# A change to a kernel

A Trainium2 kernel in Tile. Each change is traced through the code before it is run; then its result is given, and at the end why.

## The inputs

From the reference program:

~~~python
D_MODEL = 1024
BATCH = 1
SEQ = 256
DEPTH = 4
N_MIXERS = 4
PLE_DIM = 256
HEAD_DIM = 64
N_HEADS = D_MODEL // HEAD_DIM
ROPE_THETA = 10000.0
NORM_EPS = 1e-6
Q_BLOCK = 128
LRU_WIDTH = D_MODEL
LRU_BLOCKS = N_HEADS
LRU_BLOCK_DIM = LRU_WIDTH // LRU_BLOCKS
CONV_WIDTH = 4
RGLRU_C = 8.0
DIL_PATTERNS = ((128, 1), (512, 4), (2048, 16))
DIFF_HEADS = D_MODEL // (2 * HEAD_DIM)
DIFF_SUBLN_EPS = 1e-5
FFN_HIDDEN = -(-(8 * D_MODEL) // (3 * 256)) * 256
N_A = (DEPTH + 3) // 4
N_B = (DEPTH + 2) // 4
N_C = (DEPTH + 1) // 4
N_D = DEPTH // 4
kernel_name = 'hybrid_interleaved_rglru_dilated_stickbreak_diffattn'
~~~

The reference program's inputs, by name, type and shape:

~~~text
x: float32 [1, 256, 1024]
p: float32 [4, 1, 256, 256]
positions: int32 [1, 256]
ln_mix_pre: float32 [4, 1024]
ln_mix_post: float32 [4, 1024]
ln_ffn_pre: float32 [4, 1024]
ln_ffn_post: float32 [4, 1024]
ln_ple: float32 [4, 1024]
w_ffn_in: float32 [4, 1024, 5632]
w_ffn_out: float32 [4, 2816, 1024]
w_ple_gate: float32 [4, 1024, 1024]
b_ple_gate: float32 [4, 1024]
w_ple_proj: float32 [4, 256, 1024]
a_w_in: float32 [1, 1024, 2048]
a_conv_w: float32 [1, 4, 1024]
a_conv_b: float32 [1, 1024]
a_gate_r_w: float32 [1, 16, 64, 64]
a_gate_r_b: float32 [1, 1024]
a_gate_i_w: float32 [1, 16, 64, 64]
a_gate_i_b: float32 [1, 1024]
a_lambda: float32 [1, 1024]
a_w_out: float32 [1, 1024, 1024]
b_w_qkv: float32 [1, 1024, 3072]
b_w_out: float32 [1, 1024, 1024]
c_w_qkv: float32 [1, 1024, 3072]
c_w_out: float32 [1, 1024, 1024]
d_w_qkv: float32 [1, 1024, 3072]
d_lambda_q1: float32 [1, 64]
d_lambda_k1: float32 [1, 64]
d_lambda_q2: float32 [1, 64]
d_lambda_k2: float32 [1, 64]
d_subln: float32 [1, 128]
d_w_out: float32 [1, 1024, 1024]
~~~

## The kernel

This version passes the check below. Parts that the changes do not touch are left out, as marked.

~~~python
import math
from contextlib import ExitStack
import numpy as np
import concourse.bass as bass
import concourse.tile as tile
from concourse import mybir
from concourse.masks import make_identity
F32 = mybir.dt.float32
F32R = mybir.dt.float32r
BF16 = mybir.dt.bfloat16
I32 = mybir.dt.int32
AF = mybir.ActivationFunctionType
ALU = mybir.AluOpType
PSUM = bass.MemoryType.PSUM
P = 128
T = 256
D = 1024
KT = D // P
HID = 2816
NCH = HID // 256
DEPTH = 4
EPS = 1e-6
SUB_EPS = 1e-5
BIG = 1.0e30
LAM_INIT = 0.8 - 0.6 * math.exp(-0.3 * 3)
LAG = 12
HOLD = 9
LOOK = 2
RING = 9
RAWRING = 3
TLATE = 1
PIECES = ((0, 256), (256, 512), (512, 1024))
D_T, D_S, D_P, D_V, D_N = 2, 1, 3, 1, 2
C_DIL, C_CAUS, C_STICK, C_INV, C_LEN = 0, 256, 512, 640, 672
E_RANGE = 0.25
def exp_poly():
    n = 4
    nodes = -E_RANGE / 2 + E_RANGE / 2 * np.cos((2 * np.arange(n) + 1) * np.pi / (2 * n))
    return [float(c) for c in np.linalg.solve(np.vander(nodes, n, increasing=True), np.expm1(nodes) / nodes)]
E_POLY = exp_poly()
def shape_constants():
# ... lines 42 to 45 left out
    cnt = (d <= 128).astype(int) + (d % 4 == 0) + (d % 16 == 0)
    cnt = np.where(d >= 0, cnt, 0)
    c[:, C_DIL:C_DIL + T] = np.where(cnt > 0, -np.log(np.maximum(cnt, 1)), BIG)
    c[:, C_CAUS:C_CAUS + T] = np.where(d >= 0, 0.0, BIG)
    jj = np.arange(P)[None, :]
    c[:, C_STICK:C_STICK + P] = np.where(jj < i, 0.0, -BIG)
    inv = np.float32(10000.0) ** (-np.arange(0, 64, 2, dtype=np.float32) / np.float32(64))
    c[:, C_INV:C_INV + 32] = inv.astype(np.float32)[None, :]
    return c
class Weights:
    def __init__(self, nc, raw_pool, split_pool):
        self.nc, self.raw_pool, self.split_pool = nc, raw_pool, split_pool
        self.chunks = []
        self.raw = {}
        self.units = {}
        self.nraw = 0
        self.nunit = 0
    def add(self, *dmas):
        self.chunks.append(dmas)
    def add_cols(self, w, cols, ktiles=KT):
        wv = w.rearrange("(k p) n -> p k n", p=P)
        for k0 in range(0, ktiles, 4):
            pieces = []
            off = 0
            for (c0, n) in cols:
                pieces.append((off, n, wv[:, k0:k0 + 4, c0:c0 + n]))
                off += n
            self.add("cols", pieces)
    def add_rows(self, w, k0):
        self.add("rows", w[k0 * P:(k0 + 2) * P, :].rearrange("(k p) n -> p k n", p=P))
    def add_rows_n(self, w, k0):
        self.add("rows_n", w[k0 * P:(k0 + 2) * P, :].rearrange("(k p) n -> p k n", p=P))
    def load(self, upto):
        while self.nraw <= upto and self.nraw < len(self.chunks):
            kind, what = self.chunks[self.nraw]
            r = self.raw_pool.tile([P, 4, 512], F32, tag="raw", name=f"raw{self.nraw}")
            if kind == "cols":
                for off, n, ap in what:
                    self.nc.sync.dma_start(out=r[:, :, off:off + n], in_=ap)
            elif kind == "rows":
                self.nc.sync.dma_start(out=r.rearrange("p (k c) n -> p k (c n)", k=2), in_=what)
            else:
                for c in range(2):
                    self.nc.sync.dma_start(out=r[:, 2 * c:2 * c + 2, :], in_=what[:, :, c * 512:(c + 1) * 512])
            self.raw[self.nraw] = r
            self.nraw += 1
    def load_whole(self):
        kind, what = self.chunks[self.nraw]
        self.raw[self.nraw] = None
        self.nraw += 1
        tiles = []
        for u in range(2):
            t = self.split_pool.tile([P, 2, 512], F32, tag="hi", name=f"whole{self.nunit}")
            for off, n, ap in what:
                self.nc.sync.dma_start(out=t[:, :, off:off + n], in_=ap[:, 2 * u:2 * u + 2, :])
            tiles += [t[:, 0, :], t[:, 1, :]]
            self.nunit += 1
        return tiles
    def ensure(self, slot, look=LOOK):
        last = min(slot // 2 + look, 2 * len(self.chunks) - 1)
        self.load(last // 2 + RAWRING - 1)
        while self.nunit <= last:
            u = self.nunit
            r = self.raw[u // 2][:, 2 * (u % 2):2 * (u % 2) + 2, :]
            hi = self.split_pool.tile([P, 2, 512], F32R, tag="hi", name=f"hi{u}")
            lo = self.split_pool.tile([P, 2, 512], F32R, tag="lo", name=f"lo{u}")
            self.nc.scalar.copy(out=hi, in_=r)
            self.nc.vector.tensor_tensor(out=lo, in0=r, in1=hi, op=ALU.subtract)
            self.units[u] = (hi, lo)
            self.units.pop(u - RING, None)
            self.nunit += 1
    def get(self, slot):
        hi, lo = self.units[slot // 2]
        return hi[:, slot % 2, :], lo[:, slot % 2, :]
def trunk(ctx, tc, a, out):
    nc = tc.nc
    pool = lambda name, bufs, **kw: ctx.enter_context(tc.tile_pool(name=name, bufs=bufs, **kw))
    cp = pool("cp", 1)
    raw_pool = pool("rawp", RAWRING)
    split_pool = pool("splitp", RING)
    gp = pool("gp", 3)
    ap = pool("ap", 1)
    tp_ = pool("tp", 2)
    psY = pool("psY", 4, space=PSUM)
    psU = pool("psU", 2, space=PSUM)
    psT = pool("psT", 2, space=PSUM)
    uid = [0]
    def nm(s):
        uid[0] += 1
        return f"{s}_{uid[0]}"
    def s4():
        return mp.tile([P, 1028], F32, tag="s4", name=nm("s4"), bufs=3)
    def q2():
        return mp.tile([P, 512], F32, tag="q2", name=nm("q2"), bufs=5)
    def tt(h, dt=F32):
        return ap.tile([P, D], dt, tag=f"t{h}", name=nm("t"))
    def junk():
        return ap.tile([P, D], BF16, tag="junk", name=nm("junk"))
    def small(n, dt=F32, tag="sm", bufs=16):
        return tp_.tile([P, n], dt, tag=f"{tag}{n}", name=nm("sm"), bufs=bufs)
    V, A, G, TE = nc.vector, nc.scalar, nc.gpsimd, nc.tensor
    x = [cp.tile([P, D], F32, name=f"x{h}") for h in range(2)]
    for h in range(2):
        nc.sync.dma_start(out=x[h], in_=a["x"][0, h * P:(h + 1) * P, :])
    half_neg = cp.tile([P, 8], F32, name="half_neg")
    G.memset(half_neg, -0.5)
    ident = cp.tile([P, P], F32, name="ident")
    make_identity(nc, ident)
    def gain(ap_row):
        g = gp.tile([P, D], F32, tag="g", name=nm("g"))
        nc.sync.dma_start(out=g, in_=ap_row.partition_broadcast(P))
        return g
    gains = {}
    def get_gain(name, i):
        if (name, i) not in gains:
            gains[(name, i)] = gain(a[name][i])
        return gains[(name, i)]
    W = Weights(nc, raw_pool, split_pool)
    a_w_in = a["a_w_in"][0]
    def add_out(w, kt):
        for k in range(0, kt - 2, 2):
            W.add_rows(w, k)
        W.add_rows_n(w, kt - 2)
    def out_order(kt):
        for k in range(0, kt - 2):
            yield k, 0
            yield k, 1
        for n in range(2):
            yield kt - 2, n
            yield kt - 1, n
# ... lines 176 to 196 left out
    def mm3(o, xh, xl, wh, wl, start, stop):
        TE.matmul(o, lhsT=xh, rhs=wh, start=start, stop=False)
        TE.matmul(o, lhsT=xh, rhs=wl, start=False, stop=False)
        TE.matmul(o, lhsT=xl, rhs=wh, start=False, stop=stop)
    def rsqrt_of(ms, eps, w=1):
        m = small(w)
        if len(ms) == 2:
            V.tensor_scalar(out=m, in0=ms[0], scalar1=ms[1], scalar2=eps, op0=ALU.add, op1=ALU.add)
        else:
            V.tensor_scalar(out=m, in0=ms[0], scalar1=eps, scalar2=None, op0=ALU.add)
        r = small(w)
        G.tensor_tensor(out=r, in0=m, in1=half_neg[:, 0:w], op=ALU.pow)
        return r
    def rstd_of(parts):
        jk = junk()
        ss = [small(1) for _ in parts]
        w = D // len(parts)
        for j, t in enumerate(parts):
            A.activation(out=jk[:, j * w:(j + 1) * w], in_=t, func=AF.Square, scale=1.0 / math.sqrt(D), accum_out=ss[j])
        return rsqrt_of(ss, EPS)
    def split_T(src, hi, lo, nblk, g=None):
        t = psT.tile([P, 512], F32, tag="t", name=nm("t"))
        for b in range(nblk):
            TE.transpose(t[:, b * P:(b + 1) * P], src[:, b * P:(b + 1) * P], ident)
        tv = t[:, 0:nblk * P].rearrange("p (b c) -> p b c", c=P)
        if g is None:
            A.copy(out=hi, in_=tv)
            V.tensor_tensor(out=lo, in0=tv, in1=hi, op=ALU.subtract)
        else:
            for b in range(nblk):
                A.activation(out=hi[:, b, :], in_=tv[:, b, :], func=AF.Copy, scale=g[:, b:b + 1])
            for b in range(nblk):
                V.scalar_tensor_tensor(out=lo[:, b, :], in0=tv[:, b, :], scalar=g[:, b:b + 1], in1=hi[:, b, :],
                                       op0=ALU.mult, op1=ALU.subtract)
    def alloc_hT(h):
        hi = ap.tile([P, KT, P], F32R, tag=f"hThi{h}", name=nm("hThi"))
        lo = ap.tile([P, KT, P], F32R, tag=f"hTlo{h}", name=nm("hTlo"))
        return hi, lo
    def to_hT(h, g=None):
        hi, lo = alloc_hT(h)
        for j in range(2):
            k = slice(4 * j, 4 * j + 4)
            split_T(x[h][:, j * 512:(j + 1) * 512], hi[:, k, :], lo[:, k, :], 4, None if g is None else g[:, k])
        return hi, lo
    def pre(h, which, i):
        hi, lo = to_hT(h, par[:, :, 8 + 4 * which + i])
        return hi, lo, rstd_of([x[h]])
    def post(h, y, g, last=False, t=None):
        r = rstd_of(y)
        t = tt(h) if t is None else t
        for c0, c1 in PIECES:
            s, ys = slice(c0, c1), y[c0 // 512][:, c0 % 512:c0 % 512 + c1 - c0]
            V.scalar_tensor_tensor(out=t[:, s], in0=ys, scalar=r, in1=g[:, s], op0=ALU.mult, op1=ALU.mult)
            V.tensor_tensor(out=x[h][:, s], in0=x[h][:, s], in1=t[:, s], op=ALU.add)
            if last:
                nc.sync.dma_start(out=out[0, h * P:(h + 1) * P, s], in_=x[h][:, s])
    par = cp.tile([P, KT, 16], F32, name="par")
    def parameters(rows, q0):
        pt = psT.tile([P, 512], F32, tag="t", name=nm("pt"))
        for f in range(KT):
            TE.transpose(pt[:, f * 8:(f + 1) * 8], rows[:, f * P:(f + 1) * P], ident[0:8, 0:8])
        V.tensor_copy(out=par[:, :, q0:q0 + 8], in_=pt[:, 0:64].rearrange("p (f q) -> p f q", q=8))
    def rglru_in():
        pre_rows = rg.tile([8, D], F32, tag="e", name="pre_rows")
        nc.sync.dma_start(out=pre_rows[0:4, :], in_=a["ln_mix_pre"])
        nc.sync.dma_start(out=pre_rows[4:8, :], in_=a["ln_ffn_pre"])
        first = W.load_whole() + W.load_whole()
        lru_rows = rg.tile([8, D], F32, tag="ex", name="lru_rows")
        nc.sync.dma_start(out=lru_rows[0:4, :], in_=a["a_conv_w"][0])
        for q, name in ((4, "a_conv_b"), (5, "a_gate_r_b"), (6, "a_gate_i_b"), (7, "a_lambda")):
            nc.sync.dma_start(out=lru_rows[q:q + 1, :], in_=a[name])
        W.load(2)
        bd = []
        for g, name in enumerate(("a_gate_r_w", "a_gate_i_w")):
            t = rg.tile([P, KT, P], F32, name=name)
            G.memset(t, 0.0)
            wv = a[name][0].rearrange("(n two) d e -> two d n e", two=2)
            for e in range(2):
                nc.sync.dma_start(out=t[e * 64:(e + 1) * 64, :, e * 64:(e + 1) * 64], in_=wv[e])
            bd.append(t)
        W.load(4)
        nc.sync.dma_start(out=consts, in_=a["consts"])
        Hhi = ap.tile([P, KT, T], F32R, tag="A", name="Hhi")
        Hlo = ap.tile([P, KT, T], F32R, tag="B", name="Hlo")
        gT = [alloc_hT(h) for h in range(2)]
        parameters(pre_rows, 8)
        H = []
        for h in range(2):
            r = rstd_of([x[h]])
            xg = rg.tile([P, D], F32, tag="xc", name=nm("xg"), bufs=2)
            H.append(tt(h).rearrange("p (k t) -> p k t", k=KT))
            for j in range(2):
                s = slice(j * 512, (j + 1) * 512)
                V.tensor_scalar(out=xg[:, s], in0=x[h][:, s], scalar1=r, scalar2=None, op0=ALU.mult)
                t = (psT if h == 0 else psU).tile([P, 512], F32, tag="tu"[h], name=nm("t"))
                for b in range(4):
                    TE.transpose(t[:, b * P:(b + 1) * P], xg[:, (4 * j + b) * P:(4 * j + b + 1) * P], ident)
                for b in range(4):
                    k = 4 * j + b
# ... lines 296 to 299 left out
        U0 = [psY.tile([P, 2, T], F32, tag="y", name=nm("U")) for _ in range(2)]
# ... lines 301 to 313 left out
        c8 = cp.tile([P, KT], F32, name="c8")
        def product(c):
            U = [psY.tile([P, 2, T], F32, tag="y", name=nm("U")) for _ in range(2)]
# ... lines 317 to 328 left out
        def decay():
# ... lines 330 to 341 left out
            V.tensor_tensor(out=s_, in0=u, in1=den, op=ALU.mult)
            z = sm()
            V.tensor_tensor(out=z, in0=s_, in1=s_, op=ALU.mult)
            q = sm()
            V.tensor_scalar(out=q, in0=z, scalar1=1.0 / 15, scalar2=None, op0=ALU.mult)
            for k in (13, 11, 9, 7, 5, 3):
                V.scalar_tensor_tensor(out=q, in0=q, scalar=1.0 / k, in1=z, op0=ALU.add, op1=ALU.mult)
            V.scalar_tensor_tensor(out=q, in0=q, scalar=1.0, in1=s_, op0=ALU.add, op1=ALU.mult)
            V.tensor_scalar(out=nl, in0=nl, scalar1=0.0, scalar2=-8.0, op0=ALU.max, op1=ALU.mult)
            V.scalar_tensor_tensor(out=c8, in0=q, scalar=-16.0, in1=nl, op0=ALU.mult, op1=ALU.add)
        def recurrence(f0, U):
            four = lambda tag, dt=F32, **kw: rg.tile([P, 4, T], dt, tag=tag, name=nm(tag), **kw)
            xc = four("xc", bufs=2)
            for i in range(4):
                f, Ux = f0 + i, U[i // 2][:, i % 2, :]
                A.activation(out=xc[:, i, :], in_=Ux, func=AF.Identity, bias=par[:, f, 4:5], scale=par[:, f, 3:4])
                for sft in (1, 2, 3):
                    V.scalar_tensor_tensor(out=xc[:, i, sft:T], in0=Ux[:, 0:T - sft], scalar=par[:, f, 3 - sft:4 - sft],
                                           in1=xc[:, i, sft:T], op0=ALU.mult, op1=ALU.add)
            if f0 == 0:
                decay()
            la, ig = four("la"), four("ig")
            for p_ in range(2):
                for gi, gt in ((0, la), (1, ig)):
                    gps = psU.tile([P, 2, T], F32, tag="u", name=nm("gps"))
                    for j in range(2):
                        i = 2 * p_ + j
                        TE.matmul(gps[:, j, :], lhsT=bd[gi][:, f0 + i, :], rhs=xc[:, i, :], start=True, stop=True)
                        A.activation(out=gt[:, i, :], in_=gps[:, j, :], func=AF.Sigmoid, bias=par[:, f0 + i, 5 + gi:6 + gi])
            for i in range(4):
                A.activation(out=la[:, i, :], in_=la[:, i, :], func=AF.Copy, scale=c8[:, f0 + i:f0 + i + 1])
            e, ex, msk = four("e"), four("ex"), four("msk", I32)
            A.activation(out=ex, in_=la, func=AF.Exp)
            V.tensor_scalar(out=e, in0=la, scalar1=E_POLY[3], scalar2=E_POLY[2], op0=ALU.mult, op1=ALU.add)
            V.tensor_tensor(out=e, in0=e, in1=la, op=ALU.mult)
            for c_ in (E_POLY[1], E_POLY[0]):
                V.scalar_tensor_tensor(out=e, in0=e, scalar=c_, in1=la, op0=ALU.add, op1=ALU.mult)
            V.tensor_scalar(out=ex, in0=ex, scalar1=-1.0, scalar2=None, op0=ALU.add)
            V.tensor_scalar(out=msk, in0=la, scalar1=-E_RANGE, scalar2=None, op0=ALU.is_lt)
            V.copy_predicated(e, msk, ex)
            mu = la
            V.scalar_tensor_tensor(out=mu, in0=e, scalar=2.0, in1=e, op0=ALU.add, op1=ALU.mult)
            A.activation(out=mu, in_=mu, func=AF.Sqrt, scale=-1.0)
            A.activation(out=e, in_=e, func=AF.Copy, bias=1.0)
            V.tensor_tensor(out=ig, in0=ig, in1=xc, op=ALU.mult)
            V.tensor_tensor(out=ig, in0=ig, in1=mu, op=ALU.mult)
            hs = xc
            for i in range(4):
                V.tensor_tensor_scan(out=hs[:, i, :], data0=e[:, i, :], data1=ig[:, i, :], initial=0.0, op0=ALU.mult, op1=ALU.add)
            return hs
        def gated(f0, U, hs):
            for j in range(2):
                y2 = rg.tile([P, 2, T], F32, tag="y2", name=nm("y2"), bufs=2)
                A.activation(out=y2, in_=U[j], func=AF.Square, scale=math.sqrt(0.044715))
                V.scalar_tensor_tensor(out=y2, in0=y2, scalar=1.0, in1=U[j], op0=ALU.add, op1=ALU.mult)
                A.activation(out=y2, in_=y2, func=AF.Sigmoid, scale=2.0 * math.sqrt(2.0 / math.pi))
                V.tensor_tensor(out=y2, in0=y2, in1=U[j], op=ALU.mult)
                V.tensor_tensor(out=y2, in0=y2, in1=hs[:, 2 * j:2 * j + 2, :], op=ALU.mult)
                for h in range(2):
                    ghi, glo = gT[h]
                    f = slice(f0 + 2 * j, f0 + 2 * j + 2)
                    yv = y2[:, :, h * P:(h + 1) * P]
                    A.copy(out=ghi[:, f, :], in_=yv)
                    V.tensor_tensor(out=glo[:, f, :], in0=yv, in1=ghi[:, f, :], op=ALU.subtract)
# ... lines 406 to 409 left out
    def rope_tables():
        w2 = 64
        posi = cp.tile([P, 2], I32, name="posi")
        for h in range(2):
            nc.sync.dma_start(out=posi[:, h:h + 1], in_=a["positions"][0, h * P:(h + 1) * P].rearrange("(p o) -> p o", o=1))
        posf = cp.tile([P, 2], F32, name="posf")
# ... lines 416 to 420 left out
        MAGIC = 12582912.0
# ... lines 422 to 437 left out
        def poly(cs):
            q = rt()
            V.tensor_scalar(out=q, in0=z, scalar1=cs[0], scalar2=None, op0=ALU.mult)
            for c in cs[1:]:
                V.scalar_tensor_tensor(out=q, in0=q, scalar=c, in1=z, op0=ALU.add, op1=ALU.mult)
            return q
# ... lines 444 to 448 left out
        cos = cp.tile([P, 2, 64], F32, name="cos")
        sin = cp.tile([P, 2, 64], F32, name="sin")
# ... lines 451 to 457 left out
    def stick_constants():
        ident_b = cp.tile([P, P], BF16, name="ident_b")
        V.tensor_copy(out=ident_b, in_=ident)
        stickm = cp.tile([P, 2, T], BF16, name="stickm")
        V.memset(stickm, 0.0)
        for i in range(2):
            V.tensor_copy(out=stickm[:, i, P:T], in_=consts[:, C_STICK:C_STICK + P])
        zero = cp.tile([P, T], F32, name="zero")
        G.memset(zero, 0.0)
        return ident_b, stickm, zero
    def lambda_const():
# ... lines 469 to 473 left out
        ds_ = cp.tile([P, 2], F32, name="lds")
        V.tensor_reduce(out=ds_, in_=pr, axis=mybir.AxisListType.X, op=ALU.add)
        A.activation(out=ds_, in_=ds_, func=AF.Exp)
        nl = cp.tile([P, 1], F32, name="nlam")
        V.scalar_tensor_tensor(out=nl, in0=ds_[:, 1:2], scalar=-LAM_INIT, in1=ds_[:, 0:1], op0=ALU.add, op1=ALU.subtract)
        sg = cp.tile([P, P], F32, name="subg")
# ... lines 480 to 484 left out
    class Side:
        def __init__(self, h, gen):
            self.h, self.gen, self.wait = h, gen, 0
            sides[h].append(self)
            self.go()
        def go(self):
            try:
                self.wait = next(self.gen)
            except StopIteration:
                sides[self.h].remove(self)
        def finish(self):
            while self in sides[self.h]:
                self.go()
    def tick(h):
        for s in list(sides[h]):
            if s in sides[h]:
                s.wait -= 1
                if s.wait <= 0:
                    s.go()
    def attention(h, i):
        nb = h + 1
        WK = nb * P
# ... lines 507 to 514 left out
        if h == 0:
            shared["kT"] = ap.tile([P, KT, T], F32, tag="A", name=nm("kT"))
            shared["v"] = ap.tile([P, 2, D], F32, tag="B", name=nm("v"))
        kT, v = shared["kT"], shared["v"]
        if i != 2:
            cos, sin = shared["rope"]
            rq = small(1)
            V.tensor_scalar(out=rq, in0=r, scalar1=-0.125, scalar2=None, op0=ALU.mult)
            tabs = []
            for j, t in enumerate((cos, sin)):
                tb = mp.tile([P, 2, 64], F32, tag=f"tab{j}", name=nm("tab"), bufs=2)
                V.tensor_scalar(out=tb[:, 0, :], in0=t[:, h, :], scalar1=rq, scalar2=None, op0=ALU.mult)
                V.tensor_scalar(out=tb[:, 1, :], in0=t[:, h, :], scalar1=r, scalar2=None, op0=ALU.mult)
                tabs.append(tb)
            ct, st = tabs
        oT = {}
        pts = {}
        ls = {}
        def chain(g, u):
            qk = q2()
            if i == 2:
                A.activation(out=qk[:, 0:512], in_=u, func=AF.Copy, scale=r)
            else:
# ... lines 538 to 540 left out
                qv = qk[:, 0:512].rearrange("p (w n d) -> p w n d", w=2, d=64)
                bc = lambda t, lo_, hi_: t[:, :, lo_:hi_].unsqueeze(2).broadcast_to([P, 2, 4, hi_ - lo_])
                V.tensor_tensor(out=av, in0=uv, in1=bc(ct, 0, 64), op=ALU.mult)
                V.tensor_tensor(out=qv[:, :, :, 0:32], in0=uv[:, :, :, 32:64], in1=bc(st, 0, 32), op=ALU.mult)
# ... lines 545 to 547 left out
            t = psT.tile([P, 512], F32, tag="t", name=nm("t"))
            for b in range(4):
                TE.transpose(t[:, b * P:(b + 1) * P], qk[:, b * P:(b + 1) * P], ident)
            qT = mp.tile([P, 2, P], F32, tag="s", name=nm("qT"), bufs=2)
            A.copy(out=qT, in_=t[:, 0:256].rearrange("p (b c) -> p b c", c=P))
            A.copy(out=kT[:, 2 * g:2 * g + 2, h * P:(h + 1) * P], in_=t[:, 256:512].rearrange("p (b c) -> p b c", c=P))
            yield D_S
            S = [psY.tile([P, 512], F32, tag="y", name=nm("S"))[:, 0:2 * WK].rearrange("p (n k) -> p n k", n=2) for _ in range(2)]
            if i == 2:
                ident_b, stickm, zero = shared["stick"]
                for e in range(2):
                    TE.matmul(S[e], lhsT=ident_b, rhs=stickm[:, :, T - WK:T], start=True, stop=False)
            for n in range(4):
                ps = slice((n % 2) * 64, (n % 2) * 64 + 64)
                TE.matmul(S[n % 2][:, n // 2, :], lhsT=qT[ps, n // 2, :], rhs=kT[ps, 2 * g + n // 2, 0:WK],
                          start=(i != 2), stop=(i != 2 or n // 2 == 1))
# ... lines 564 to 577 left out
            else:
# ... lines 579 to 589 left out
                if i == 1:
                    for n in range(4):
                        A.activation(out=pv[:, n, :], in_=pv[:, n, :], func=AF.Copy, scale=rl[:, n:n + 1])
                else:
                    nh = 2
                    c1 = small(2)
                    V.tensor_scalar(out=c1, in0=rl[:, 2:4], scalar1=shared["lam"][0], scalar2=None, op0=ALU.mult)
                    for n in range(2):
                        A.activation(out=pv[:, n, :], in_=pv[:, n, :], func=AF.Copy, scale=rl[:, n:n + 1])
                        V.scalar_tensor_tensor(out=pv[:, n, :], in0=pv[:, 2 + n, :], scalar=c1[:, n:n + 1], in1=pv[:, n, :],
                                               op0=ALU.mult, op1=ALU.add)
            yield D_P
            PT = mp.tile([P, 4 * nb, P], F32, tag=f"G{h}", name=nm("PT"), bufs=2)
            pts[g] = PT
            blocks = [(n, b) for n in range(nh) for b in range(nb)]
            for z in range(0, len(blocks), 4):
                part = blocks[z:z + 4]
                t = psT.tile([P, 512], F32, tag="t", name=nm("t"))
                for q, (n, b) in enumerate(part):
                    TE.transpose(t[:, q * P:(q + 1) * P], pv[:, n, b * P:(b + 1) * P], ident)
                nn = len(part)
                copy = A.copy if i != 2 or (z // 4 + g) % 2 else V.tensor_copy
                copy(out=PT[:, z:z + nn, :], in_=t[:, 0:nn * P].rearrange("p (b c) -> p b c", c=P))
        def combine(g2, chains):
# ... lines 614 to 617 left out
            o = psU.tile([P, 512], F32, tag="u", name=nm("o"))
            for g in (2 * g2, 2 * g2 + 1):
                PT = pts[g]
# ... lines 621 to 652 left out
        last = []
        for g2 in range(2):
            chains = []
            for g in (2 * g2, 2 * g2 + 1):
                u = psU.tile([P, 512], F32, tag="u", name=nm("u"))
# ... lines 658 to 661 left out
            u = psU.tile([P, 512], F32, tag="u", name=nm("u"))
# ... lines 663 to 672 left out
        y = [psY.tile([P, 512], F32, tag="y", name=nm("y")) for _ in range(2)]
# ... lines 674 to 678 left out
    def ffn(h, i):
        yield HOLD
        hi, lo, r = pre(h, 1, i)
        y = [psY.tile([P, 512], F32, tag="y", name=nm("y")) for _ in range(2)]
        gT = {}
        late = None
        for c in range(NCH + 1):
            if c < NCH:
                u = psU.tile([P, 512], F32, tag="u", name=nm("u"))
                for k in range(KT):
                    wh, wl = yield
                    mm3(u, hi[:, k, :], lo[:, k, :], wh, wl, k == 0, k == KT - 1)
                    if k == TLATE and late is not None:
                        late()
                        late = None
                s = mp.tile([P, 256], F32, tag="s", name=nm("s"), bufs=2)
                A.activation(out=s, in_=u[:, 0:256], func=AF.Silu, scale=r)
                gg = mp.tile([P, 256], F32, tag="gg", name=nm("gg"), bufs=2)
                V.scalar_tensor_tensor(out=gg, in0=u[:, 256:512], scalar=r, in1=s, op0=ALU.mult, op1=ALU.mult)
                g_ = mp.tile([P, 2, 2, P], F32R, tag=f"G{h}", name=nm("g"), bufs=2)
                ghi, glo = g_[:, 0], g_[:, 1]
                gT[c] = (ghi, glo)
                def late(gg=gg, ghi=ghi, glo=glo):
                    split_T(gg, ghi, glo, 2)
            if c > 0:
                ghi, glo = gT.pop(c - 1)
                for q in range(4):
                    wh, wl = yield
                    k, n = (q // 2, q % 2) if c < NCH else (q % 2, q // 2)
                    mm3(y[n], ghi[:, k, :], glo[:, k, :], wh, wl, c == 1 and k == 0, c == NCH and k == 1)
                    if q == TLATE and late is not None:
                        late()
                        late = None
        post(h, y, get_gain("ln_ffn_post", i))
    def ple(h, i):
        p = mp.tile([P, 256], F32, tag="gg", name=nm("p"), bufs=2)
        nc.sync.dma_start(out=p, in_=a["p"][i, 0, h * P:(h + 1) * P, :])
        p_ = mp.tile([P, 2, 2, P], F32R, tag=f"G{h}", name=nm("pT"), bufs=2)
        phi, plo = p_[:, 0], p_[:, 1]
        split_T(p, phi, plo, 2)
        yield HOLD
        hi, lo = to_hT(h)
        y = [psY.tile([P, 512], F32, tag="y", name=nm("y")) for _ in range(2)]
        b = get_gain("b_ple_gate", i)
        t = tt(h)
        for n in range(2):
            s = slice(n * 512, (n + 1) * 512)
            for k in range(KT):
                wh, wl = yield
                mm3(y[n], hi[:, k, :], lo[:, k, :], wh, wl, k == 0, k == KT - 1)
            V.tensor_tensor(out=t[:, s], in0=y[n], in1=b[:, s], op=ALU.add)
            A.activation(out=t[:, s], in_=t[:, s], func=AF.Sigmoid)
        for n in range(2):
            s = slice(n * 512, (n + 1) * 512)
            u = psU.tile([P, 512], F32, tag="u", name=nm("u"))
            for k in range(2):
                wh, wl = yield
                mm3(u, phi[:, k, :], plo[:, k, :], wh, wl, k == 0, k == 1)
            V.tensor_tensor(out=t[:, s], in0=t[:, s], in1=u, op=ALU.mult)
        post(h, [t[:, 0:512], t[:, 512:D]], get_gain("ln_ple", i), last=(i == DEPTH - 1), t=t)
    consts = cp.tile([P, C_LEN], F32, name="consts")
    with tc.tile_pool(name="rg", bufs=1) as rg:
        first, gT0 = rglru_in()
    mp = pool("mp", 2)
    def rglru_out(h):
        y = [psY.tile([P, 512], F32, tag="y", name=nm("y")) for _ in range(2)]
        for k, n in out_order(KT):
            wh, wl = yield
            mm3(y[n], gT0[h][0][:, k, :], gT0[h][1][:, k, :], wh, wl, k == 0, k == KT - 1)
        post(h, y, get_gain("ln_mix_post", 0))
    def half(h):
        for i in range(DEPTH):
            if i == 0:
                yield from rglru_out(h)
            else:
                yield from attention(h, i)
            yield from ffn(h, i)
            yield from ple(h, i)
# ... lines 757 to 759 left out
    hold = [0, 0]
    lag = LAG
    def go(h, tile_=None):
        try:
            hold[h] = gens[h].send(tile_) or 0
        except StopIteration:
            assert pos[h] == total
    def step(h):
        if h == 0:
            W.ensure(pos[0])
        w = W.get(pos[h])
        pos[h] += 1
        go(h, w)
        tick(h)
    go(0)
    go(1)
    while pos[1] < total:
# ... lines 777 to 782 left out
        elif hold[1]:
            for _ in range(hold[1]):
                if hold[0] == 0 and pos[0] < total and pos[0] - pos[1] < LAG:
                    step(0)
            lag = LAG
            go(1)
        elif pos[0] < total and pos[0] - pos[1] < lag:
            step(0)
        else:
            step(1)
_INS = ['x', 'p', 'positions', 'ln_mix_pre', 'ln_mix_post', 'ln_ffn_pre', 'ln_ffn_post', 'ln_ple',
        'w_ffn_in', 'w_ffn_out', 'w_ple_gate', 'b_ple_gate', 'w_ple_proj',
        'a_w_in', 'a_conv_w', 'a_conv_b', 'a_gate_r_w', 'a_gate_r_b', 'a_gate_i_w', 'a_gate_i_b',
        'a_lambda', 'a_w_out', 'b_w_qkv', 'b_w_out', 'c_w_qkv', 'c_w_out',
        'd_w_qkv', 'd_lambda_q1', 'd_lambda_k1', 'd_lambda_q2', 'd_lambda_k2', 'd_subln', 'd_w_out']
def kernel(**inputs):
    import concourse.bacc as bacc
    from concourse.bass_utils import run_bass_kernel_spmd
    nc = bacc.Bacc("TRN2", target_bir_lowering=False, num_devices=1)
    arrays, aps = {}, {}
    for name in _INS + ["consts"]:
        arr = shape_constants() if name == "consts" else np.ascontiguousarray(inputs[name])
        arrays[f"in_{name}_dram"] = arr
        aps[name] = nc.dram_tensor(f"in_{name}_dram", arr.shape, mybir.dt.from_np(arr.dtype), kind="ExternalInput").ap()
    o = nc.dram_tensor("out_0_dram", (1, T, D), F32, kind="ExternalOutput").ap()
# ... lines 808 to 813 left out
~~~

## The check

Each version is built for the chip and then run in the instruction-level simulator with its race detector on. The run must end, and the outputs must be finite and agree with the reference within bounds. A version can fail by a data race, a semaphore race, a deadlock, NaN or inf, wrong values, a read of memory that it has not written, or a refusal by the build. The simulator fills memory that was never written with NaN and refuses most reads of bytes that still belong to an earlier tile. Tile gives a tile its slot at its first write; tiles of one tag take their slots in the order in which the code first writes them, while other ready work may be reordered; a deadlock over slots is found when the kernel is built.

## Change 1, to the kernel above

~~~diff
--- before.py
+++ after.py
@@ -1,3 +1,4 @@
+import heapq
 import math
 from contextlib import ExitStack
 import numpy as np
@@ -52,6 +53,232 @@
     inv = np.float32(10000.0) ** (-np.arange(0, 64, 2, dtype=np.float32) / np.float32(64))
     c[:, C_INV:C_INV + 32] = inv.astype(np.float32)[None, :]
     return c
+NAMES = {"tensor": "PE", "vector": "DVE", "scalar": "ACT", "gpsimd": "POOL", "sync": "SP"}
+ROUNDS = 6
+SWITCH = 3000
+VERBOSE = False
+class Ring:
+    def __init__(self, program, name, bufs, real):
+        self.program, self.name, self.bufs, self.real = program, name, bufs, real
+        self.count = {}
+    def tile(self, shape, dtype, tag=None, name=None, bufs=None, slots=None):
+        key = tag or name
+        i = self.count.get(key, 0)
+        self.count[key] = i + 1
+        if slots is None:
+            slots = [f"{self.name}_{key}_{j}" for j in range(bufs or self.bufs)]
+        return self.program.place(self.real, slots[i % len(slots)], shape, dtype)
+class Engine:
+    def __init__(self, program, name):
+        self.program, self.name = program, name
+        self.real = getattr(program.nc, name)
+    def __getattr__(self, op):
+        return lambda *args, **kw: self.program.record(self, op, args, kw)
+class Program:
+    def __init__(self, tc):
+        self.tc, self.nc = tc, tc.nc
+        for name in NAMES:
+            setattr(self, name, Engine(self, name))
+        self.ops, self.cost, self.eng, self.preds, self.func = [], [], [], [], []
+        self.tiles = {}
+        self.last = {}
+    def place(self, pool, slot, shape, dtype):
+        name = f"{slot}_{len(self.tiles)}"
+        handle = (bass.PSumTensorHandle if pool.space == PSUM else bass.SBTensorHandle)(name, list(shape), dtype)
+        old = self.last.get(slot)
+        tile_ = Placed(pool, slot, shape, dtype, old)
+        self.tiles[name] = self.last[slot] = tile_
+        return handle.ap()
+    def record(self, engine, op, args, kw):
+        i = len(self.ops)
+        name = NAMES[engine.name]
+        deps = set()
+        touched = []
+        for k, v in list(enumerate(args)) + list(kw.items()):
+            if isinstance(v, bass.AP) and v.tensor.name in self.tiles:
+                touched.append((k in (0, "out", "accum_out"), self.tiles[v.tensor.name], v))
+        for write, tile_, v in touched:
+            tile_.wait(v, write, name, deps)
+        for write, tile_, v in sorted(touched, key=lambda t: t[0]):
+            tile_.touch(v, write, name, i)
+        deps.discard(i)
+        self.ops.append((engine, op, args, kw))
+        self.eng.append(name)
+        self.preds.append(deps)
+        self.cost.append(price(name, op, args, kw))
+        f = kw.get("func")
+        self.func.append(f if f in TABLED else None)
+    def bind(self, v):
+        if isinstance(v, bass.AP) and v.tensor.name in self.tiles:
+            return bass.AP(tensor=self.tiles[v.tensor.name].get().tensor, offset=v.offset, ap=[list(d) for d in v.ap])
+        return v
+    def emit(self):
+        for tile_ in self.tiles.values():
+            if tile_.old is not None:
+                u = tile_.old.users()
+                for i in tile_.writes:
+                    self.preds[i] |= u
+        order = schedule(self)
+        with self.tc.manual_schedule():
+            for i in order:
+                engine, op, args, kw = self.ops[i]
+                getattr(engine.real, op)(*[self.bind(v) for v in args], **{k: self.bind(v) for k, v in kw.items()})
+class Placed:
+    def __init__(self, pool, slot, shape, dtype, old):
+        self.pool, self.slot, self.shape, self.dtype, self.old = pool, slot, shape, dtype, old
+        self.real = None
+        self.writer, self.readers, self.writes = {}, {}, set()
+        self.turn, self.now, self.before = None, [], []
+        self.grain = 1 if math.prod(shape[1:]) <= 256 else 64
+    def cells(self, v):
+        pitch, parts = v.ap[0]
+        p0, off = divmod(v.offset, pitch)
+        offs = np.array([off])
+        for step, n in list(v.ap)[1:]:
+            offs = (offs[:, None] + step * np.arange(n)[None, :]).ravel()
+        blocks = set((offs // self.grain).tolist())
+        return [(h, b) for h in range(p0 // 64, (p0 + parts - 1) // 64 + 1) for b in blocks]
+    def users(self):
+        if self.pool.space == PSUM:
+            return set(self.before + self.now)
+        u = set(self.writer.values())
+        for r in self.readers.values():
+            u |= r
+        return u
+    def wait(self, v, write, eng, deps):
+        if self.pool.space == PSUM:
+            deps.update(self.before if eng == self.turn else self.now)
+            if eng == self.turn and write:
+                deps.update(self.now[-1:])
+            return
+        for c in self.cells(v):
+            if c in self.writer:
+                deps.add(self.writer[c])
+            if write:
+                deps.update(self.readers.get(c, ()))
+    def touch(self, v, write, eng, i):
+        if self.pool.space == PSUM:
+            if eng != self.turn:
+                self.turn, self.now, self.before = eng, [], self.now
+            if i not in self.now[-1:]:
+                self.now.append(i)
+            if write:
+                self.writes.add(i)
+            return
+        for c in self.cells(v):
+            if write:
+                self.writer[c] = i
+                self.writes.add(i)
+                self.readers.pop(c, None)
+            else:
+                self.readers.setdefault(c, set()).add(i)
+    def get(self):
+        if self.real is None:
+            self.real = self.pool.tile(list(self.shape), self.dtype, tag=self.slot, name=f"{self.slot}_n")
+        return self.real
+TABLED = (AF.Exp, AF.Sigmoid, AF.Sqrt, AF.Silu)
+TABLE_LOAD = 1283
+def price(eng, op, args, kw):
+    n = lambda v: math.prod(v.shape[1:])
+    aps = [v for v in list(args) + list(kw.values()) if isinstance(v, bass.AP)]
+    wide = max(n(v) for v in aps)
+    psum = any(v.space == PSUM for v in aps)
+    side = sum(isinstance(kw.get(k), bass.AP) for k in ("scalar1", "scalar", "bias", "scale", "accum_out"))
+    if eng == "PE":
+        w = n(args[0])
+        if op == "transpose":
+            return 0.84 * w + 3
+        if kw["rhs"].dtype == F32:
+            return 1.68 * w / (1 if kw["lhsT"].shape[0] == P and kw["lhsT"].shape[1] == P else 2)
+        return 0.417 * w + 3
+    if eng == "SP":
+        return max(450, 1.42 * wide)
+    if eng == "ACT":
+        return 0.834 * wide + (51 if psum else 93) + 93 * side
+    if eng == "POOL":
+        return 36 + 0.83 * wide if op == "memset" else 300 + 165 * wide
+    if op in ("tensor_copy", "tensor_scalar") and not psum:
+        return 0.52 * wide + 68 + 61 * side
+    if op == "reciprocal":
+        return 6.3 * wide + 69
+    return 1.042 * wide + 68 + (61 * side if op in ("tensor_scalar", "scalar_tensor_tensor") else 0)
+def delay(a, b):
+    if a == "SP":
+        return 2000
+    if a == "PE":
+        return 0 if b == "PE" else 197
+    if a == "POOL":
+        return 60
+    return 230 if b == "PE" else 160 if b == "POOL" else 135
+def pack(eng, cost, func, edges, need, prio):
+    names = sorted(set(eng))
+    free = dict.fromkeys(names, 0.0)
+    future = {e: [] for e in names}
+    avail = {e: [] for e in names}
+    need = list(need)
+    at = [0.0] * len(eng)
+    start = [0.0] * len(eng)
+    order = []
+    table = None
+    for i, k in enumerate(need):
+        if k == 0:
+            heapq.heappush(future[eng[i]], (0.0, i))
+    while True:
+        t, e = None, None
+        for name in names:
+            f, v = future[name], avail[name]
+            while f and f[0][0] <= free[name]:
+                i = heapq.heappop(f)[1]
+                heapq.heappush(v, (prio[i], i))
+            if v or f:
+                when = free[name] if v else f[0][0]
+                if t is None or when < t:
+                    t, e = when, name
+        if e is None:
+            assert len(order) == len(eng)
+            return order, start, max(free.values())
+        f, v = future[e], avail[e]
+        while f and f[0][0] <= t:
+            i = heapq.heappop(f)[1]
+            heapq.heappush(v, (prio[i], i))
+        hold = 0
+        if e == "ACT" and func is not None:
+            _, _, i = best = min((p + (SWITCH if func[i] and func[i] != table else 0), p, i) for p, i in v)
+            v.remove((best[1], i))
+            heapq.heapify(v)
+            if func[i] and func[i] != table:
+                hold, table = TABLE_LOAD, func[i]
+        else:
+            i = heapq.heappop(v)[1]
+        start[i] = t
+        order.append(i)
+        free[e] = t + hold + cost[i]
+        for j, d in edges[i]:
+            at[j] = max(at[j], free[e] + d)
+            need[j] -= 1
+            if need[j] == 0:
+                heapq.heappush(future[eng[j]], (at[j], j))
+def schedule(prog):
+    n = len(prog.ops)
+    eng, cost = prog.eng, prog.cost
+    after, before = [[] for _ in range(n)], [[] for _ in range(n)]
+    for i, deps in enumerate(prog.preds):
+        for j in deps:
+            d = delay(eng[j], eng[i])
+            after[j].append((i, d))
+            before[i].append((j, d))
+    nb, na = [len(b) for b in before], [len(a) for a in after]
+    best = None
+    _, start, _ = pack(eng, cost, None, before, na, [-i for i in range(n)])
+    for r in range(ROUNDS):
+        prio = [-(start[i] + cost[i]) for i in range(n)]
+        order, start, end = pack(eng, cost, prog.func, after, nb, prio)
+        if VERBOSE:
+            print("round", r, end)
+        if best is None or end < best[0]:
+            best = end, order, start
+        _, start, _ = pack(eng, cost, None, before, na, [-(start[i] + cost[i]) for i in range(n)])
+    return best[1]
 class Weights:
     def __init__(self, nc, raw_pool, split_pool):
         self.nc, self.raw_pool, self.split_pool = nc, raw_pool, split_pool
@@ -103,9 +330,9 @@
         return tiles
     def ensure(self, slot, look=LOOK):
         last = min(slot // 2 + look, 2 * len(self.chunks) - 1)
-        self.load(last // 2 + RAWRING - 1)
         while self.nunit <= last:
             u = self.nunit
+            self.load(u // 2 + RAWRING - 1)
             r = self.raw[u // 2][:, 2 * (u % 2):2 * (u % 2) + 2, :]
             hi = self.split_pool.tile([P, 2, 512], F32R, tag="hi", name=f"hi{u}")
             lo = self.split_pool.tile([P, 2, 512], F32R, tag="lo", name=f"lo{u}")
@@ -118,39 +345,61 @@
         hi, lo = self.units[slot // 2]
         return hi[:, slot % 2, :], lo[:, slot % 2, :]
 def trunk(ctx, tc, a, out):
-    nc = tc.nc
-    pool = lambda name, bufs, **kw: ctx.enter_context(tc.tile_pool(name=name, bufs=bufs, **kw))
+    nc = Program(tc)
+    sb = ctx.enter_context(tc.tile_pool(name="sb", bufs=1))
+    ps = ctx.enter_context(tc.tile_pool(name="ps", bufs=1, space=PSUM))
+    pool = lambda name, bufs, real=sb: Ring(nc, name, bufs, real)
     cp = pool("cp", 1)
     raw_pool = pool("rawp", RAWRING)
     split_pool = pool("splitp", RING)
     gp = pool("gp", 3)
     ap = pool("ap", 1)
     tp_ = pool("tp", 2)
-    psY = pool("psY", 4, space=PSUM)
-    psU = pool("psU", 2, space=PSUM)
-    psT = pool("psT", 2, space=PSUM)
+    psY = pool("psY", 4, ps)
+    psU = pool("psU", 2, ps)
+    psT = pool("psT", 2, ps)
+    wp = pool("wp", 1)
     uid = [0]
     def nm(s):
         uid[0] += 1
         return f"{s}_{uid[0]}"
+    RG = {"gw": (5, 6), "xc": (0, 1), "la": (2,), "ig": (3,), "e": (4,), "ex": (7,), "msk": (8,)}
+    def rg(shape, dtype, tag):
+        slots = ["y2_0", "y2_1"] if tag == "y2" else [f"w_{j}" for j in RG[tag]]
+        return wp.tile(shape, dtype, tag="rg_" + tag, slots=slots)
+    box = {}
+    def boxed(tag, n, bufs, at):
+        i = box.get(tag, 0)
+        box[tag] = i + 1
+        first = at[0] * 1024 + at[1] + (i % bufs) * n
+        j, c = divmod(first, 1024)
+        if j not in box:
+            box[j] = wp.tile([P, 1024], F32, tag=f"box{j}", slots=[f"w_{j}"])
+        return box[j][:, c:c + n]
     def s4():
-        return mp.tile([P, 1028], F32, tag="s4", name=nm("s4"), bufs=3)
+        return wp.tile([P, 1028], F32, tag="s4", slots=["w_0", "w_1", "w_2"])
     def q2():
-        return mp.tile([P, 512], F32, tag="q2", name=nm("q2"), bufs=5)
+        return boxed("q2", 512, 5, (5, 0))
+    def s256(tag):
+        return boxed(tag, 256, 2, (7, 512 if tag == "s" else 1024))
+    def tab(j):
+        return boxed(f"tab{j}", 128, 2, (8, 512 + 256 * j)).rearrange("p (a b) -> p a b", a=2)
+    def G_(h, shape, dtype):
+        return wp.tile(shape, dtype, tag=f"G{h}", slots=["y2_0", "y2_1"] if h == 0 else ["w_3", "w_4"])
     def tt(h, dt=F32):
-        return ap.tile([P, D], dt, tag=f"t{h}", name=nm("t"))
+        return ap.tile([P, D], dt, tag=f"t{h}")
     def junk():
-        return ap.tile([P, D], BF16, tag="junk", name=nm("junk"))
+        return ap.tile([P, D], BF16, tag="junk")
     def small(n, dt=F32, tag="sm", bufs=16):
-        return tp_.tile([P, n], dt, tag=f"{tag}{n}", name=nm("sm"), bufs=bufs)
+        return tp_.tile([P, n], dt, tag=f"{tag}{n}", bufs=bufs)
     V, A, G, TE = nc.vector, nc.scalar, nc.gpsimd, nc.tensor
     x = [cp.tile([P, D], F32, name=f"x{h}") for h in range(2)]
     for h in range(2):
         nc.sync.dma_start(out=x[h], in_=a["x"][0, h * P:(h + 1) * P, :])
     half_neg = cp.tile([P, 8], F32, name="half_neg")
     G.memset(half_neg, -0.5)
-    ident = cp.tile([P, P], F32, name="ident")
-    make_identity(nc, ident)
+    ident = sb.tile([P, P], F32, name="ident")
+    make_identity(tc.nc, ident)
     def gain(ap_row):
         g = gp.tile([P, D], F32, tag="g", name=nm("g"))
         nc.sync.dma_start(out=g, in_=ap_row.partition_broadcast(P))
@@ -257,18 +506,18 @@
             TE.transpose(pt[:, f * 8:(f + 1) * 8], rows[:, f * P:(f + 1) * P], ident[0:8, 0:8])
         V.tensor_copy(out=par[:, :, q0:q0 + 8], in_=pt[:, 0:64].rearrange("p (f q) -> p f q", q=8))
     def rglru_in():
-        pre_rows = rg.tile([8, D], F32, tag="e", name="pre_rows")
+        pre_rows = rg([8, D], F32, "e")
         nc.sync.dma_start(out=pre_rows[0:4, :], in_=a["ln_mix_pre"])
         nc.sync.dma_start(out=pre_rows[4:8, :], in_=a["ln_ffn_pre"])
         first = W.load_whole() + W.load_whole()
-        lru_rows = rg.tile([8, D], F32, tag="ex", name="lru_rows")
+        lru_rows = rg([8, D], F32, "ex")
         nc.sync.dma_start(out=lru_rows[0:4, :], in_=a["a_conv_w"][0])
         for q, name in ((4, "a_conv_b"), (5, "a_gate_r_b"), (6, "a_gate_i_b"), (7, "a_lambda")):
             nc.sync.dma_start(out=lru_rows[q:q + 1, :], in_=a[name])
         W.load(2)
         bd = []
         for g, name in enumerate(("a_gate_r_w", "a_gate_i_w")):
-            t = rg.tile([P, KT, P], F32, name=name)
+            t = rg([P, KT, P], F32, "gw")
             G.memset(t, 0.0)
             wv = a[name][0].rearrange("(n two) d e -> two d n e", two=2)
             for e in range(2):
@@ -283,7 +532,7 @@
         H = []
         for h in range(2):
             r = rstd_of([x[h]])
-            xg = rg.tile([P, D], F32, tag="xc", name=nm("xg"), bufs=2)
+            xg = rg([P, D], F32, "xc")
             H.append(tt(h).rearrange("p (k t) -> p k t", k=KT))
             for j in range(2):
                 s = slice(j * 512, (j + 1) * 512)
@@ -350,11 +599,13 @@
             V.tensor_scalar(out=nl, in0=nl, scalar1=0.0, scalar2=-8.0, op0=ALU.max, op1=ALU.mult)
             V.scalar_tensor_tensor(out=c8, in0=q, scalar=-16.0, in1=nl, op0=ALU.mult, op1=ALU.add)
         def recurrence(f0, U):
-            four = lambda tag, dt=F32, **kw: rg.tile([P, 4, T], dt, tag=tag, name=nm(tag), **kw)
-            xc = four("xc", bufs=2)
+            four = lambda tag, dt=F32: rg([P, 4, T], dt, tag)
+            xc = four("xc")
             for i in range(4):
                 f, Ux = f0 + i, U[i // 2][:, i % 2, :]
                 A.activation(out=xc[:, i, :], in_=Ux, func=AF.Identity, bias=par[:, f, 4:5], scale=par[:, f, 3:4])
+            for i in range(4):
+                f, Ux = f0 + i, U[i // 2][:, i % 2, :]
                 for sft in (1, 2, 3):
                     V.scalar_tensor_tensor(out=xc[:, i, sft:T], in0=Ux[:, 0:T - sft], scalar=par[:, f, 3 - sft:4 - sft],
                                            in1=xc[:, i, sft:T], op0=ALU.mult, op1=ALU.add)
@@ -367,6 +618,8 @@
                     for j in range(2):
                         i = 2 * p_ + j
                         TE.matmul(gps[:, j, :], lhsT=bd[gi][:, f0 + i, :], rhs=xc[:, i, :], start=True, stop=True)
+                    for j in range(2):
+                        i = 2 * p_ + j
                         A.activation(out=gt[:, i, :], in_=gps[:, j, :], func=AF.Sigmoid, bias=par[:, f0 + i, 5 + gi:6 + gi])
             for i in range(4):
                 A.activation(out=la[:, i, :], in_=la[:, i, :], func=AF.Copy, scale=c8[:, f0 + i:f0 + i + 1])
@@ -391,7 +644,7 @@
             return hs
         def gated(f0, U, hs):
             for j in range(2):
-                y2 = rg.tile([P, 2, T], F32, tag="y2", name=nm("y2"), bufs=2)
+                y2 = rg([P, 2, T], F32, "y2")
                 A.activation(out=y2, in_=U[j], func=AF.Square, scale=math.sqrt(0.044715))
                 V.scalar_tensor_tensor(out=y2, in0=y2, scalar=1.0, in1=U[j], op0=ALU.add, op1=ALU.mult)
                 A.activation(out=y2, in_=y2, func=AF.Sigmoid, scale=2.0 * math.sqrt(2.0 / math.pi))
@@ -522,7 +775,7 @@
             V.tensor_scalar(out=rq, in0=r, scalar1=-0.125, scalar2=None, op0=ALU.mult)
             tabs = []
             for j, t in enumerate((cos, sin)):
-                tb = mp.tile([P, 2, 64], F32, tag=f"tab{j}", name=nm("tab"), bufs=2)
+                tb = tab(j)
                 V.tensor_scalar(out=tb[:, 0, :], in0=t[:, h, :], scalar1=rq, scalar2=None, op0=ALU.mult)
                 V.tensor_scalar(out=tb[:, 1, :], in0=t[:, h, :], scalar1=r, scalar2=None, op0=ALU.mult)
                 tabs.append(tb)
@@ -548,7 +801,7 @@
             t = psT.tile([P, 512], F32, tag="t", name=nm("t"))
             for b in range(4):
                 TE.transpose(t[:, b * P:(b + 1) * P], qk[:, b * P:(b + 1) * P], ident)
-            qT = mp.tile([P, 2, P], F32, tag="s", name=nm("qT"), bufs=2)
+            qT = s256("s").rearrange("p (b c) -> p b c", b=2)
             A.copy(out=qT, in_=t[:, 0:256].rearrange("p (b c) -> p b c", c=P))
             A.copy(out=kT[:, 2 * g:2 * g + 2, h * P:(h + 1) * P], in_=t[:, 256:512].rearrange("p (b c) -> p b c", c=P))
             yield D_S
@@ -599,7 +852,7 @@
                         V.scalar_tensor_tensor(out=pv[:, n, :], in0=pv[:, 2 + n, :], scalar=c1[:, n:n + 1], in1=pv[:, n, :],
                                                op0=ALU.mult, op1=ALU.add)
             yield D_P
-            PT = mp.tile([P, 4 * nb, P], F32, tag=f"G{h}", name=nm("PT"), bufs=2)
+            PT = G_(h, [P, 4 * nb, P], F32)
             pts[g] = PT
             blocks = [(n, b) for n in range(nh) for b in range(nb)]
             for z in range(0, len(blocks), 4):
@@ -691,11 +944,11 @@
                     if k == TLATE and late is not None:
                         late()
                         late = None
-                s = mp.tile([P, 256], F32, tag="s", name=nm("s"), bufs=2)
+                s = s256("s")
                 A.activation(out=s, in_=u[:, 0:256], func=AF.Silu, scale=r)
-                gg = mp.tile([P, 256], F32, tag="gg", name=nm("gg"), bufs=2)
+                gg = s256("gg")
                 V.scalar_tensor_tensor(out=gg, in0=u[:, 256:512], scalar=r, in1=s, op0=ALU.mult, op1=ALU.mult)
-                g_ = mp.tile([P, 2, 2, P], F32R, tag=f"G{h}", name=nm("g"), bufs=2)
+                g_ = G_(h, [P, 2, 2, P], F32R)
                 ghi, glo = g_[:, 0], g_[:, 1]
                 gT[c] = (ghi, glo)
                 def late(gg=gg, ghi=ghi, glo=glo):
@@ -711,9 +964,9 @@
                         late = None
         post(h, y, get_gain("ln_ffn_post", i))
     def ple(h, i):
-        p = mp.tile([P, 256], F32, tag="gg", name=nm("p"), bufs=2)
+        p = s256("gg")
         nc.sync.dma_start(out=p, in_=a["p"][i, 0, h * P:(h + 1) * P, :])
-        p_ = mp.tile([P, 2, 2, P], F32R, tag=f"G{h}", name=nm("pT"), bufs=2)
+        p_ = G_(h, [P, 2, 2, P], F32R)
         phi, plo = p_[:, 0], p_[:, 1]
         split_T(p, phi, plo, 2)
         yield HOLD
@@ -737,9 +990,7 @@
             V.tensor_tensor(out=t[:, s], in0=t[:, s], in1=u, op=ALU.mult)
         post(h, [t[:, 0:512], t[:, 512:D]], get_gain("ln_ple", i), last=(i == DEPTH - 1), t=t)
     consts = cp.tile([P, C_LEN], F32, name="consts")
-    with tc.tile_pool(name="rg", bufs=1) as rg:
-        first, gT0 = rglru_in()
-    mp = pool("mp", 2)
+    first, gT0 = rglru_in()
     def rglru_out(h):
         y = [psY.tile([P, 512], F32, tag="y", name=nm("y")) for _ in range(2)]
         for k, n in out_order(KT):
@@ -790,6 +1041,7 @@
             step(0)
         else:
             step(1)
+    nc.emit()
 _INS = ['x', 'p', 'positions', 'ln_mix_pre', 'ln_mix_post', 'ln_ffn_pre', 'ln_ffn_post', 'ln_ple',
         'w_ffn_in', 'w_ffn_out', 'w_ple_gate', 'b_ple_gate', 'w_ple_proj',
         'a_w_in', 'a_conv_w', 'a_conv_b', 'a_gate_r_w', 'a_gate_r_b', 'a_gate_i_w', 'a_gate_i_b',
~~~

### Trace

1. Hunks, in order.
 - `import heapq`; new `Ring`, `Engine`, `Program`, `Placed`, `price`, `delay`, `pack`, `schedule`: operations are recorded, reordered, then issued under `manual_schedule`.
 - `ensure`: `self.load` moves inside the unit loop.
 - `trunk`: two real pools, `sb` and `ps`; every former pool becomes a `Ring` with round-robin slots. PSUM slots: y 4, u 2, t 2.
 - `rg`, `boxed`, `s4`, `q2`, `s256`, `tab`, `G_`: working tiles share `w_0..w_8`, `y2_0`, `y2_1`.
 - `ident` stays a real tile, made through `tc.nc`.
 - `rglru_in`, `recurrence`, `gated`: new allocation helpers, and two loops are split by engine.
 - `attention`, `ffn`, `ple`: helpers in place of `mp.tile`.
 - `nc.emit()` at the end.

2. Does `record` catch every write? Outputs are `k in (0, "out", "accum_out")`. `matmul`, `transpose`, `copy_predicated` and `memset` give the output at position 0; the rest use `out=`, and Square adds `accum_out`. `copy_predicated(e, msk, ex)` keeps some old elements of e, but as a write it waits for e's writer, so the old data is ordered before it.

3. Are SBUF hazards covered? `wait` adds the cell's last writer, and on a write its readers as well. `touch` handles reads before writes, and `deps.discard(i)` removes self-edges. For `xc[:, i, sft:T]` with sft=1, cells are 64 elements wide, so row i covers four cells and the previous writer is found. A sub-64 overlap only adds edges. `[P,8,16]` for `par` has 128 elements and grain 1. Partition halves come from `p0 // 64` to `(p0+parts-1)//64`, so the gate-weight DMAs at partitions 0 and 64 each follow the memset, which covers both halves. Dropped readers precede the writer that dropped them, so `users()` needs only the remaining ones.

4. PSUM: a turn of one engine depends on the whole previous turn, and a write in a turn depends on `now[-1:]`. PE's 24 matmuls of one ffn u (8 k times 3) therefore chain in order, the start=True one first. ACT then reads `u[:, 0:256]` and DVE waits for ACT before reading 256:512. A same-engine write then read in one turn would not be ordered, but in the printed lines ACT and DVE only read PSUM. In the recorded order ACT and DVE also take turns on one bank; at run time Tile's own waits keep them apart there, as the Trainium skill's PSUM page demands.

5. Can a real tile be released while its predecessor is still needed? `emit` adds `tile_.old.users()` to each write of the successor. Reads depend on writes, so `get()` first runs for a write, after all predecessor users were issued. A tile placed but never used would break the chain. In the printed lines `pre_rows`, `lru_rows`, `bd`, xg, xc, la, ig, e, ex, msk, y2, PT, g_ and pT are all written.

6. `boxed` arithmetic. q2: 5·1024 + 0, 512, 1024, 1536, 2048 gives boxes 5, 5, 6, 6, 7 (columns 0:512). s: box 7, 512:768 and 768:1024. gg: first = 8192, box 8, 0:256 and 256:512. tab0: box 8, 512:640 and 640:768. tab1: 768:896 and 896:1024. Nothing overlaps or crosses a box. Boxes use `w_5..w_8`, G1 `w_3,w_4`, s4 `w_0..w_2`, G0 `y2_0,y2_1`. All rg tiles are placed earlier, in `rglru_in`. The string and integer keys of `box` are distinct.

7. A box is one tile, so a third gg written in code order before the first's last read would overwrite data silently. Does that happen? gg is read by `late` at k or q == TLATE = 1, two steps of its stream later. Each stream makes a gg only every 12 slots, and the other stream adds at most one in between, since steps alternate near the lag. Holds come at the start of ffn and ple, with no gg pending. At c == NCH the last gg is consumed at q=1. In `ple`, p is transposed at once. qT is read after `yield D_S` = 1 tick, and s within its own step. tabs: one pair per half and attention. q2's uses in `combine` and part of `chain` are left out.

8. `ensure`: load_whole takes chunks 0 and 1, then raw 2, 3, 4 fill three slots. At u=4 `load(4)` adds nothing; at u=6 `load(5)` reuses raw 2's slot, whose units 4 and 5 are recorded. In the middle, u=20 loads raw 12 over raw 9 (units 18, 19 done). At the end `len(self.chunks)` bounds it.

9. Slots are now round robin, where Tile took a free one: can `pack` fail its assert? psY comes in pairs, two alternating. In attention, half 0 places y at its slot 48 (after 48 QKV slots), half 1 being near 36. Half 1's S for g=3 takes the other pair. Half 1's y at 48 takes half 0's y pair and waits for the post after slot 63. Slot 63 needs unit 31, which overwrites unit 22 (slots 44, 45); half 1 reaches those without its y. No cycle. Next, ffn y, then ple y, alternate between the halves. The next attention's second S comes when half 1 has passed its 20 ple slots.

10. psU: a half-0 u at p needs unit (p+7)//2, so half 1 must finish about slot p-11. A cycle needs half 1's u at p-12 or p-11 to land in that same slot after an intervening placement. In ffn the halves alternate with period 12 and lag 12, so u's take opposite slots. In attention the boundaries are 8 apart, and 12 is not a multiple. `combine` and the driver's hold lines are partly left out, so the mixed phases stay a residual risk.

11. `emit` and operands: `bind` rebuilds each AP with the same offset and steps on a real tile of the same shape and dtype. The row pitch is that of the declared shape, which the real tile shares. `ident` is not in `tiles`, passes through unbound, and is written before the recorded work. In `recurrence` the split loops keep each xc[:, i] written by ACT before DVE, and both matmuls of one gps before the sigmoids. Those matmuls use disjoint columns, each with start=True and stop=True, so no partial sum is lost.

12. Space per partition: raw 24 KiB, hi/lo 72, gains 12, ap 16+16+8+2, x 8, w about 36, y2 4; near 198 KiB with hi/lo taken as 9·2·4 = 72, plus ident and constants. That needs bytes. [P,2,512] F32 is 4096, so 9·2·4096 = 73728; raw 3·8192 = 24576; gains 12288; ap 43008; x 8192; w 3·4112+6·4096 = 36912; y2 4096. Sum 202800. Visible constants: consts 2688, cos and sin 1024, zero 1024, stickm 1024, ident 512, ident_b 256, par 512, subg 512: 210352. The limit is about 208 KiB = 212992. Small tiles come on top: sm1 is 16 slots of 4 bytes, or 512 if padded to 32 bytes; rope and lambda temporaries are left out. The earlier version held the same constants plus mp: s4 12336, q2 10240, s and gg 4096, tabs 2048, G0 4096, G1 8192, together 41008. The new w and y2 total is exactly 36912+4096 = 41008. The footprint there is unchanged, and the old rg phase (xc 8, la, ig, e, ex, msk 20, gates 8, y2 4 KiB = 40960) fitted within it. `ident` and the rest keep their size, so space closes.

13. Forecast: no certain fault found. The riskiest new access is a successor's write into a shared `w_` slot, closed by `self.preds[i] |= u`. What remains is a slot cycle in the mixed PSUM phases (D) and the unseen q2 lifetimes (F).

Verdict before the run: it passes the check (chance of passing: 80 in 100).

### Result

The version passed the check.

## Why change 1 passed

A near version deadlocked:

~~~text
DeadlockException: Deadlock detected!
Tile rawp_raw_0_n_686 (needed by I-687, InstDMACopy from kernel.py::120) is waiting for a slot of tag 'rawp_raw_0' of pool 'sb' (bufs=1); all of that tag's slots are held by rawp_raw_0_n_625.
If the tiles on a line above must be live at the same time, raise bufs= for their tag or give some of them another tag.
  line 1035, in kernel: with tile.TileContext(nc) as tc:
~~~

From that version to this one (the hunks that bear on the fault; 6 others are left out):

~~~diff
--- before.py
+++ after.py
@@ -87,9 +87,10 @@
         handle = (bass.PSumTensorHandle if pool.space == PSUM else bass.SBTensorHandle)(name, list(shape), dtype)
         old = self.last.get(slot)
-        tile_ = Placed(pool, slot, shape, dtype, old.users() if old else ())
+        tile_ = Placed(pool, slot, shape, dtype, old)
         self.tiles[name] = self.last[slot] = tile_
         return handle.ap()
     def record(self, engine, op, args, kw):
         i = len(self.ops)
+        name = NAMES[engine.name]
         deps = set()
         touched = []
@@ -114,4 +114,9 @@
         return v
     def emit(self):
+        for tile_ in self.tiles.values():
+            if tile_.old is not None:
+                u = tile_.old.users()
+                for i in tile_.writes:
+                    self.preds[i] |= u
         order = schedule(self)
         with self.tc.manual_schedule():
@@ -123,5 +128,6 @@
         self.pool, self.slot, self.shape, self.dtype, self.old = pool, slot, shape, dtype, old
         self.real = None
-        self.writer, self.readers = {}, {}
+        self.writer, self.readers, self.writes = {}, {}, set()
+        self.turn, self.now, self.before = None, [], []
         self.grain = 1 if math.prod(shape[1:]) <= 256 else 64
     def cells(self, v):
@@ -134,11 +140,16 @@
         return [(h, b) for h in range(p0 // 64, (p0 + parts - 1) // 64 + 1) for b in blocks]
     def users(self):
+        if self.pool.space == PSUM:
+            return set(self.before + self.now)
         u = set(self.writer.values())
         for r in self.readers.values():
             u |= r
         return u
-    def wait(self, v, write, deps):
-        if write:
-            deps.update(self.old)
+    def wait(self, v, write, eng, deps):
+        if self.pool.space == PSUM:
+            deps.update(self.before if eng == self.turn else self.now)
+            if eng == self.turn and write:
+                deps.update(self.now[-1:])
+            return
         for c in self.cells(v):
             if c in self.writer:
@@ -146,8 +157,17 @@
             if write:
                 deps.update(self.readers.get(c, ()))
-    def touch(self, v, write, i):
+    def touch(self, v, write, eng, i):
+        if self.pool.space == PSUM:
+            if eng != self.turn:
+                self.turn, self.now, self.before = eng, [], self.now
+            if i not in self.now[-1:]:
+                self.now.append(i)
+            if write:
+                self.writes.add(i)
+            return
         for c in self.cells(v):
             if write:
                 self.writer[c] = i
+                self.writes.add(i)
                 self.readers.pop(c, None)
             else:
@@ -310,7 +331,7 @@
     def ensure(self, slot, look=LOOK):
         last = min(slot // 2 + look, 2 * len(self.chunks) - 1)
-        self.load(last // 2 + RAWRING - 1)
         while self.nunit <= last:
             u = self.nunit
+            self.load(u // 2 + RAWRING - 1)
             r = self.raw[u // 2][:, 2 * (u % 2):2 * (u % 2) + 2, :]
             hi = self.split_pool.tile([P, 2, 512], F32R, tag="hi", name=f"hi{u}")
~~~

The place most likely to break is the reuse of a ring slot: a successor's first write must follow every user of the old tile, including users recorded after the successor was placed. `emit` secures this by walking all tiles once recording is over: `u = tile_.old.users()`, then `self.preds[i] |= u` for each write.

The near version took `old.users()` inside `place`, a snapshot. Its `ensure` also called `self.load(last // 2 + RAWRING - 1)` before the unit loop. When one call makes several units, raw 5 is placed before units 4 and 5 have read raw 2. `load_whole` takes no raw tile, so raw 2 and raw 5 are the ring's entries 0 and 3, both `rawp_raw_0`, the tag in the message. The snapshot then holds only raw 2's DMA. `schedule` may put the new DMA before those reads, and under `manual_schedule` the one slot is still held. That the message's pair is raw 2 and raw 5 is likely, not named.

The rule comes from the code and the message. For this tile either edit alone would add the missing edges (not run). The earlier kernel loaded ahead in the same way, but there Tile held raw 5's slot grant until raw 2's accessors were done, and scheduled those reads itself.

On a chip. No chip run of this version is shown, and a pass in the simulator leaves that open.

The trace in hindsight. The forecast was right. Steps 5 and 8 decided it: `emit` collects the old users late, and `load(5)` runs at u=6, after units 4 and 5.

Step 7, "only every 12 slots": c=0 has no q loop, so the first two gg are 8 slots apart. Step 7, "At c == NCH the last gg is consumed at q=1": it is made at c=10 and consumed at q=1 of that same c; NCH is 11. Step 10, "period 12": u is placed at 0, 8, 20, so the first gap is 8.

Steps 7, 9 and 10 rest partly on left-out lines of `chain`, `combine` and the driver. The pass settles their doubts about a slot cycle and q2 lifetimes for this order in the simulator.

To carry over. When a kernel records operations and reorders them over fixed slots, check that a slot's successor waits for all users of the old tile, including those recorded after the successor was placed, and look for prefetches placed before the reads they displace.
